# A change to a kernel

A Trainium2 kernel in Tile. Each change is traced through the code before it is run; then its result is given, and at the end why.

## The inputs

From the reference program:

~~~python
D_MODEL = 1024
BATCH = 1
SEQ = 1024
DEPTH = 1
MEM_LEN = 256
HEAD_DIM = 64
MIX_WIDTH = D_MODEL
DA_WIDTH = MIX_WIDTH // 2
SB_WIDTH = MIX_WIDTH - DA_WIDTH
DA_HEADS = DA_WIDTH // (2 * HEAD_DIM)
DA_V = 2 * HEAD_DIM
SB_HEADS = SB_WIDTH // HEAD_DIM
DA_Q_COLS = DA_HEADS * 2 * HEAD_DIM
DA_K_COLS = DA_HEADS * 2 * HEAD_DIM
DA_V_COLS = DA_HEADS * DA_V
SB_COLS = SB_HEADS * HEAD_DIM
IN_COLS = DA_Q_COLS + DA_K_COLS + DA_V_COLS + 3 * SB_COLS
ROT_DIM = HEAD_DIM // 4
ROPE_THETA = 500000.0
X_HEADS = 4
X_HEAD_DIM = D_MODEL // X_HEADS
D_FF = 4 * D_MODEL
Q_BLOCK = 128
EPS = 1e-6
MIX_WIDTH_2 = D_MODEL
ATTN_WIDTH = MIX_WIDTH_2 // 2
ATTN_Q_HEADS = ATTN_WIDTH // HEAD_DIM
ATTN_KV_HEADS = 2
KV_WIDTH = ATTN_KV_HEADS * HEAD_DIM
WINDOW = 128
ATTN_BLOCK = 128
RWKV_WIDTH = MIX_WIDTH_2 // 4
RWKV_HEADS = RWKV_WIDTH // HEAD_DIM
DECAY_LORA = 64
ICLR_LORA = 64
RWKV_LN_EPS = 64e-5
GLA_VAL_WIDTH = MIX_WIDTH_2 // 4
GLA_HEADS = 4
GLA_KEY_WIDTH = GLA_VAL_WIDTH // 2
def setup_inputs(seed=0):
    out = dict(first_inputs(seed))
    for name, value in second_inputs(seed + 1).items():
        if name != "x":
            out[name + "_2"] = value
    return out
def setup_inputs(seed=0):
    import zlib
    import numpy as np
    out = dict(_drawn_inputs(seed))
    spreads = {}
    factors = {'lambda_k1': 3.172,
     'lambda_q2': 3.367,
     'g_subln': 4.938,
     'g_cross': 8.0,
     'g_mem': 8.0,
     'g_mlp': 3.213,
     'norm_post_2': 4.094,
     'attn_sinks_2': 8.0,
     'rwkv_mu_w_2': 8.0,
     'rwkv_mu_a_2': 3.406,
     'rwkv_w2_2': 2.9,
     'rwkv_a0_2': 7.812,
     'rwkv_k_k_2': 11.116,
     'rwkv_k_a_2': 4.223,
     'rwkv_ln_w_2': 5.723,
     'rwkv_ln_b_2': 36.663,
     'gla_gk_b_2': 4.56,
     'gla_norm_w_2': 7.051}
    for name, (base, spread) in spreads.items():
        noise = np.random.default_rng([zlib.crc32(name.encode()), seed]).standard_normal(out[name].shape)
        drawn = base * np.exp(spread * noise) if base else spread * noise
        out[name] = __import__('jax').numpy.asarray(drawn.astype(out[name].dtype))
    for name, factor in factors.items():
        out[name] = (out[name] * factor).astype(out[name].dtype)
    return out
~~~

## The kernel

This version passes the check below. Parts that the changes do not touch are left out, as marked.

~~~python
import math
from contextlib import ExitStack
import numpy as np
import concourse.bass as bass
import concourse.tile as tile
from concourse import mybir
from concourse.bacc import Bacc
from concourse.bass_utils import run_bass_kernel_spmd
F32 = mybir.dt.float32
F32R = mybir.dt.float32r
BF16 = mybir.dt.bfloat16
I32 = mybir.dt.int32
# ... lines 13 to 16 left out
DRAM = bass.MemoryType.DRAM
P = 128
D = 1024
T = 1024
KT = D // P
CH = 512
NB = T // P
MEM = 256
HD = 64
# ... lines 26 to 39 left out
def prep(a):
# ... lines 41 to 75 left out
    hd = lambda c, h: w2[:, c + HD * h : c + HD * (h + 1)]
    pair = lambda c, h: np.concatenate([hd(c, h), hd(c, h + 4)], 1)
# ... lines 78 to 112 left out
    gm = [g[:, (np.arange(P) >> l) & 1 == 1] for l, g in enumerate(gm)]
# ... lines 114 to 117 left out
def chain(*gens):
    for g in gens:
        yield from g
def weave(main, fill, ratio, flush=True):
    got = 0.0
    for cost in main:
        got += cost * ratio if cost > 0 else -cost
        while got > 0:
            x = next(fill, None)
            if not x:
                break
            got -= abs(x)
    if flush:
        for _ in fill:
            pass
# ... lines 133 to 140 left out
class K:
# ... lines 142 to 160 left out
    def split(s, hi, lo, src, scale=None, eng=None):
# ... lines 162 to 227 left out
    def wpiece(s, pool, src, tag, n, kts, fix=None, k0=0):
        st = s.tl(s.wp, [P, kts, n], "stg")
# ... lines 230 to 233 left out
        for _ in range(2):
            p, t = pool, tag
            if tag is None:
                p, t = (s.wp, "wh") if s.turn % (8 + s.BUFS["wv"]) < 8 else (pool, "wv")
# ... lines 238 to 304 left out
    def g_start(s, at, xp, w_src, res, vsrc, beside):
# ... lines 306 to 313 left out
        wp = []
        for kt in range(KT):
            if kt == 2:
                s.consts_b()
            if kt % 2 == 0 and kt > 0:
                wp.append(s.wpiece(at, w_src[:, kt : kt + 2, :], None, 256, 2))
            st = s.tl(s.wk, [P, T + 1], "pw")
            for c in range(2):
                cs = slice(c * CH, (c + 1) * CH)
                s.nc.sync.dma_start(st[:, cs], A["xT"][kt * P : (kt + 1) * P, cs])
                if kt == c == 0:
                    wp.append(s.wpiece(at, w_src[:, 0:2, :], None, 256, 2))
# ... lines 326 to 333 left out
            wh, wl = [z[:, kt % 2, :] for z in wp[-1]]
# ... lines 335 to 340 left out
        def more(n):
            for _ in range(n):
                next(beside, None)
# ... lines 344 to 425 left out
    def g_sb_qk(s, at, w, res):
        wh, wl = w
        for c in range(2):
            ps = s.ps()
            yield from s.g_proj_F(c, wh, wl, slice(0, P), ps)
            res["q"].append(s.stack_q(at, ps))
            ps = s.ps()
            yield from s.g_proj_F(c, wh, wl, slice(P, 2 * P), ps)
# ... lines 434 to 436 left out
    def g_sb_v(s, at, w, vs):
        wh, wl = w
        vs[:] = [s.tl(at, [P, NB, P], "v") for _ in range(2)]
        for b in range(NB):
            ps = s.ps()
            yield from s.g_proj_T(b, wh, wl, 256, ps[:, :256])
# ... lines 443 to 493 left out
        hi, lo = (s.tl(pool, [P, KT, CH], "act", F32R) for _ in range(2))
# ... lines 495 to 505 left out
        for mt in range(8):
# ... lines 507 to 517 left out
    def g_df_proj(s, at, w, res):
        nc = s.nc
        V = nc.vector
        wh, wl = w
        for c in range(2):
            u = s.tl(at, [P, 4, 256], "u")
            for b in range(4):
                blk = c * 4 + b
                ps = s.ps()
                yield from s.g_proj_T(blk, wh, wl, 256, ps[:, :256])
                while b == 0 and s.pend:
                    yield from s.pend.pop(0)()
# ... lines 530 to 551 left out
    def df_units(s, hd, res, v):
# ... lines 553 to 555 left out
        def unit(i):
# ... lines 557 to 608 left out
            def d(o):
# ... lines 610 to 614 left out
                s.put_y(hd, i // 4, y)
# ... lines 616 to 622 left out
    def g_units(s, units, tail, each=0):
        lag = s.LAG
        for k, un in enumerate(units):
            if each and each[k] > 0:
                yield -each[k]
            tail.append([0, un])
            for e in list(tail):
                un_ = e[1]
                for z, stg in enumerate(un_):
# ... lines 632 to 635 left out
                if e[0] > lag[len(un_) - 1]:
                    tail.remove(e)
    def g_drain(s, tail):
        lag = s.LAG
        while tail:
            for e in list(tail):
                for z, stg in enumerate(e[1]):
# ... lines 643 to 646 left out
                if e[0] > lag[len(e[1]) - 1]:
                    tail.remove(e)
    def mix(s):
        tc = s.tc
        xp = s.xp
        with tc.tile_pool(name="at", bufs=2, reuse_waits="tile") as at, tc.tile_pool(name="wk", bufs=2, reuse_waits="tile") as s.wk, tc.tile_pool(
            name="tb", bufs=1, reuse_waits="tile"
        ) as tb, tc.tile_pool(name="smA", bufs=4, reuse_waits="tile") as s.sm:
# ... lines 655 to 665 left out
            def fill(n, out):
                for _ in range(n):
# ... lines 668 to 671 left out
                    if kind == "v":
                        yield from s.g_sb_v(at, w, vs[idx])
                    else:
                        res = {"q": [], "k": []}
                        out.append((kind, idx, res))
                        yield from (s.g_sb_qk if kind == "s" else s.g_df_proj)(at, w, res)
# ... lines 678 to 687 left out
            tail = []
            s.ydf = None
            s.LAG = (0, 2, 4, 5)
            while out:
                kind, idx, res = out.pop(0)
# ... lines 693 to 705 left out
                weave(s.g_units(units, tail, each), more, (ratio - sum(each)) / total)
            s.ydf = s.get_halves(xp, s.yd, 0, ((3, 0), (3, 1)) if s.LAG[3] > 4 else ((3, 1),))
            for _ in s.g_drain(tail):
                pass
            s.LAG = K.LAG
    def g_wout_sb(s, at, xp):
# ... lines 712 to 715 left out
        while s.pend:
            yield from s.pend.pop(0)()
# ... lines 718 to 722 left out
        yield from s.g_half(at, None, s.A["w_out"], 4, ysb, evac)
# ... lines 724 to 751 left out
            def f(st, k0):
                z = st[:, :, half * HD : half * HD + HD]
                mu = s.v2(name)[:, k0 : k0 + 4, None].to_broadcast([P, 4, HD])
                s.nc.gpsimd.tensor_tensor(z, z, mu, ALU.mult)
# ... lines 756 to 765 left out
    def wload_next(s):
        s.wnext = None
        if s.wlist:
            src, n, kts, parts, fix = s.wlist.pop(0)
# ... lines 770 to 777 left out
    def wout_df(s, n, mem):
        def evac(mt, c, ps):
            s.add_h(mt, c, ps)
            s.h_done(n, mt, c)
            if c == 0:
                next(mem, None)
        for _ in s.g_half(None, None, None, 0, s.ydf, evac):
# ... lines 785 to 856 left out
        for mt in range(8):
# ... lines 858 to 876 left out
        for _ in range(2):
# ... lines 878 to 888 left out
    def x_units(s, qp, hd, q, r16):
        nc = s.nc
        V = nc.vector
        def chunk(c):
            u = {}
            def a(b):
# ... lines 895 to 899 left out
                for m in range(2):
                    kk = s.kx[:, 2 * hd + m]
# ... lines 902 to 920 left out
            def pv():
                for dv in range(2):
                    ps = s.ps()
                    cols = slice(hd * MEM + dv * P, hd * MEM + (dv + 1) * P)
                    for m in range(2):
                        s.mm3(ps, s.vx[:, m, 0, cols], s.vx[:, m, 1, cols], *u["t"][m], m == 0, m == 1)
                    row = 2 * hd + dv
# ... lines 928 to 938 left out
    def cross(s, n, pools):
# ... lines 940 to 943 left out
        with s.tc.tile_pool(name="qp", bufs=2, reuse_waits="tile") as qp:
# ... lines 945 to 947 left out
            tail = []
            s.oh = None
            for hd in range(4):
                q = res
                res = []
                units = s.x_units(qp, hd, q, r16)
                if hd < 3:
                    weave(s.g_units(units, tail), s.g_xq(qp, n, res), 1.1 * 41500 / 21000)
                else:
# ... lines 957 to 962 left out
                    weave(
                        s.g_units(units, tail), s.g_half(None, None, None, 0, o0, s.add_h), 41500 / 21000
                    )
                    for _ in s.g_drain(tail):
# ... lines 967 to 971 left out
        for _ in s.g_half(None, None, None, 4, s.oh, evac):
            pass
        return n2
    def mlp(s, n, done):
        nc, A = s.nc, s.A
        V = nc.vector
        with s.tc.tile_pool(name="ml", bufs=2, reuse_waits="tile") as ml, s.tc.tile_pool(name="adp", bufs=1, reuse_waits="tile") as s.adp:
            ada = s.g_ada()
            R = ml.tile([P, T], F32, name="Rm", bufs=1)
            for g in range(4):
# ... lines 982 to 999 left out
                for mt in range(8):
                    wh, wl = s.wget()
                    for c in range(2):
                        held.append(up(mt, c))
                        if g or mt > 1:
                            next(ada, None)
# ... lines 1006 to 1013 left out
                        while held:
                            act(*held.pop(0))
                for cs in ((0, 1),) if g < 3 else ((0,), (1,)):
                    for mt in range(8):
                        wh, wl = s.wget()
                        for c in cs:
                            down(mt, c)
                            if g < 2:
                                next(ada, None)
# ... lines 1023 to 1032 left out
    def fin_done(s, mt, c):
# ... lines 1034 to 1036 left out
        s.nc.sync.dma_start(s.hd[mt * P : (mt + 1) * P, c * CH : (c + 1) * CH], hh)
# ... lines 1038 to 1069 left out
    def build(s, out):
        tc, nc = s.tc, s.nc
        with tc.tile_pool(name="cst", bufs=1) as s.cst, tc.tile_pool(
            name="psp", bufs=8, space=PSUM
        ) as s.psp, tc.tile_pool(name="drm", bufs=1, space=DRAM) as drm, tc.tile_pool(name="xp", bufs=4, reuse_waits="tile") as s.xp:
            s.yd = drm.tile([D, T], F32, name="yd")
            s.od = drm.tile([D, T], F32, name="od")
            s.hd = drm.tile([D, T], F32, name="hd")
            s.zd = drm.tile([D, CH], F32, name="zd")
            s.cd = drm.tile([1, D], F32, name="cd")
            s.pd = drm.tile([15 * P, T], F32, name="pd")
            s.bd = drm.tile([2 * P, T], F32, name="bd")
            s.rkd = drm.tile([2, 2, P, 40 * HD], F32, name="rkd")
            s.turn = 0
            s.consts()
            with tc.tile_pool(name="wp", bufs=2, reuse_waits="tile") as s.wp:
                s.mix()
                s.tail_pools(out)
    def tail_pools(s, out):
        tc = s.tc
        wp = s.wp
        if True:
            with tc.tile_pool(name="xq", bufs=4, reuse_waits="tile") as s.xq, tc.tile_pool(
                name="wk2", bufs=2, reuse_waits="tile"
            ) as s.wk, tc.tile_pool(name="smB", bufs=4, reuse_waits="tile") as s.sm:
                n = s.prep_norm(1, [s.xq] * 4)
                s.wstart(wp)
                with tc.tile_pool(name="mm", bufs=1, reuse_waits="tile") as mp:
                    mem = s.g_mem(mp)
                    s.wout_df(n, mem)
                    for _ in mem:
                        pass
                    s.mem_kv(n)
                n = s.cross(n, [s.xp, s.xp, s.xq, s.xq])
                s.fin_init()
                def done(mt, c):
                    s.fin_done(mt, c)
                    if c == 1 and mt == 1:
                        s.fin_stats(0)
                    if c == 1 and mt == 2:
                        hi, lo = (s.tl(s.xp, [P, KT, CH], "act", F32R) for _ in range(2))
                        s.fin_input(0, hi, lo, s.wk)
                s.mlp(n, done)
                s.lo_eng = s.nc.gpsimd
                pre = [s.p2a_mm(0)]
                s.fin_stats(1)
                pre.append(s.p2a_mm(0))
            s.block2(wp, pre, out)
    def block2(s, wp, pre, out):
        tc, nc = s.tc, s.nc
        with tc.tile_pool(name="b2", bufs=1, reuse_waits="tile") as b2, tc.tile_pool(name="wk3", bufs=2, reuse_waits="tile") as s.wk, tc.tile_pool(
            name="smC", bufs=4, reuse_waits="tile"
        ) as s.sm:
            s.vt = b2.tile([P, NB, 400], F32, name="vt")
            s.b2_consts(b2)
            with tc.tile_pool(name="lo", bufs=1, reuse_waits="tile") as s.lop:
                with tc.tile_pool(name="wt", bufs=1, reuse_waits="tile") as wt:
                    with tc.tile_pool(name="pp", bufs=2, reuse_waits="tile") as pp:
                        vt = s.vt_load(wt, wp)
                        def beside(m):
                            if m == 1:
                                hi = s.tl(s.xp, [P, KT, CH], "act", F32R)
                                lo = s.lop.tile([P, KT, CH], F32R, tag="lo1", name="lo1")
                                s.slow = s.fin_steps(1, hi, lo, s.wk)
                            for _ in range(2 if m >= 2 else 0):
                                next(vt, None)
                            if m == 7:
                                for _ in vt:
                                    pass
                        for _ in chain(s.g_p2a(pp, 0, pre, beside), s.g_vt()):
                            pass
                rest = s.g_p2b(1)
                weave(
                    chain(s.g_rwkv(0), s.g_gla(0)), chain(s.g_p2b(0), s.take(rest, s.K0)),
                    0.25
                )
                with tc.tile_pool(name="pp", bufs=2, reuse_waits="tile") as pp:
                    weave(
                        s.g_window0(), chain(s.g_p2a(pp, 1), s.take(rest, s.K1)),
                        0.9
                    )
# ... lines 1151 to 1163 stand in the diff
        n = len(s.wlist) - n
        while len(s.wlist) > n:
            yield next(gen)
    def pooled(gen, name):
        def g(s, c):
            with s.tc.tile_pool(name=name, bufs=1, reuse_waits="tile") as pool:
                yield from gen(s, pool, c)
        return g
    AG, AQ, AK, RG, GG, GQ, GK = 0, 4, 8, 9, 11, 13, 14
    def b2_consts(s, b2):
        nc, A = s.nc, s.A
        V = nc.vector
        s.b64 = b2.tile([P, P], F32, name="b64")
        nc.sync.dma_start(s.b64, A["c_b64"])
        s.rst = b2.tile([P, CH], F32, name="rst")
        nc.sync.dma_start(s.rst, A["c_rst"])
        s.lo2 = b2.tile([P, 256], F32, name="lo2")
        nc.sync.dma_start(s.lo2, A["lo2"])
        s.rkb = b2.tile([P, 2, P], F32, name="rkb")
        for pr in range(2):
            V.tensor_scalar(s.rkb[:, pr, :], s.b64, s.v2("rk", pr), None, ALU.mult)
        s.omu = b2.tile([P, 8], F32, name="omu")
        V.tensor_scalar(s.omu[:, 0:6], s.v2("mu"), -1.0, 1.0, ALU.mult, ALU.add)
        V.tensor_scalar(s.omu[:, 6:8], s.v2("ka"), -1.0, 1.0, ALU.mult, ALU.add)
        s.hv = b2.tile([P, 9], F32, name="hv")
        for z, nm in enumerate(("w0", "a0", "lnw", "lnb")):
            V.tensor_scalar(s.hv[:, 2 * z : 2 * z + 2], s.v2(nm), 0.5, None, ALU.mult)
        V.tensor_scalar(s.hv[:, 8:9], s.v2("gnw"), 0.5, None, ALU.mult)
        s.b15 = b2.tile([P, 1], F32, name="b15")
        V.memset(s.b15, 15 * math.log(2.0))
        s.last = b2.tile([P, 8], F32, name="last")
        V.memset(s.last, 0.0)
        s.lend = b2.tile([P, 2, 16], F32, name="lend")
        s.lref = b2.tile([P, 2, 16], F32, name="lref")
        s.rm = b2.tile([P, 2, HD], F32, name="rm")
        nc.sync.dma_start(s.rm, A["c_rm"])
        s.i64 = b2.tile([P, HD], F32, name="i64")
        nc.sync.dma_start(s.i64, A["c_i64"])
        s.S2 = b2.tile([P, 2, HD], F32, name="S2")
        V.memset(s.S2, 0.0)
        s.gb = b2.tile([P, CH], F32, name="gb")
        s.h4 = b2.tile([P, 4], F32, name="h4")
        nc.sync.dma_start(s.h4, A["c_h4"])
        s.gk2 = b2.tile([16, P], F32, name="gk2")
        nc.sync.dma_start(s.gk2, A["gk2"])
        s.SG = b2.tile([P, 256], F32, name="SG0")
        V.memset(s.SG, 0.0)
    def put_rows(s, d, row, c, t):
        s.nc.sync.dma_start(d[row * P : (row + 1) * P, c * CH : (c + 1) * CH], t)
    def get_rows(s, t, d, row, c):
        s.nc.sync.dma_start(t, d[row * P : (row + 1) * P, c * CH : (c + 1) * CH])
    def vt_load(s, wt, wp):
        s.vtw = []
        for k in range(KT):
            st = s.tl(wp, [P, 4, P], "stg").rearrange("p a b -> p (a b)")[:, :400]
            s.nc.sync.dma_start(st, s.A["w2t"][:, k, :])
            hl = [wt.tile([P, 400], F32R, name=s.nm("wt4")) for _ in range(2)]
            s.split(hl[0], hl[1], st)
            s.vtw.append(hl)
            yield
    def g_vt(s):
        wh, wl = (lambda kt: s.vtw[kt][0]), (lambda kt: s.vtw[kt][1])
        for b in range(NB):
            ps = s.ps()
            for i, cost in enumerate(s.g_proj_T(b, wh, wl, 400, ps[:, :400])):
                if s.steps and i % 3 == 0:
                    s.steps.pop(0)()
                if s.slow and i % 4 == 0:
                    s.slow.pop(0)()
                yield cost
            s.nc.scalar.activation(s.vt[:, b, :], ps[:, :400], AF.Copy)
    def p2a_mm(s, c):
        wh, wl = s.wget()
        ps = s.ps()
        for _ in s.g_proj_F(c, wh, wl, slice(0, None), ps):
            pass
        return ps
    def g_p2a(s, pp, c, pre=(), beside=None):
        nc, A = s.nc, s.A
        V = nc.vector
# ... lines 1244 to 1247 left out
        for m in range(8):
            if m < len(pre):
                ps = pre[m]
            else:
                wh, wl = s.wget()
                ps = s.ps()
                for i, cost in enumerate(s.g_proj_F(c, wh, wl, every, ps)):
                    if steps and (8 * m + i) % 3 == 0:
                        steps.pop(0)()
                    if s.slow and i == 0:
                        s.slow.pop(0)()
# ... lines 1259 to 1286 left out
            steps += prep.pop(0)
# ... lines 1288 to 1339 left out
            x["pb"] = s.ps()
            mm(x["pb"], s.rkb[:, pr, :], m["r"], start=True, stop=True)
            V.tensor_tensor(x["kk"], x["kk"], x["n"], ALU.mult)
            V.tensor_tensor(x["RK"][:, :, 1, :], q3(x["kp"]), q3(x["e3"]), ALU.mult)
        def f11():
            V.scalar_tensor_tensor(x["RK"][:, :, 3, :], q3(x["kk"]), -1.0, q3(x["e2"]), ALU.mult, ALU.mult)
            V.tensor_tensor(x["a"], x["kk"], x["a"], ALU.mult)
        def f12():
            V.tensor_tensor(x["RK"][:, :, 0, :], q3(x["a"]), q3(x["e3"]), ALU.mult)
            act(x["RK"][:, :, 4, :], q3(m["v"]), AF.Copy)
            V.tensor_tensor(m["v"], x["pb"], m["v"], ALU.mult)
        def f13():
            s.nc.sync.dma_start(s.rkd[c, pr], x["RK"].rearrange("p j s t -> p (j s t)"))
            s.put_rows(s.bd, pr, c, m["v"])
        return [[f0, f1, f2, f3, f4, f5, f6, f7, f8], [f9, f10, f11], [f12, f13]]
    P2B = [(17, "silu", RG), (18, "silu", RG + 1), (15, "copy", GQ), (16, "copy", GK)]
    P2B += [(19, "silu", GG), (20, "silu", GG + 1), (0, "copy", AK)]
    P2B += [(z, "copy", z + 3) for z in range(1, 5)] + [(z, "silu", z - 5) for z in range(5, 9)]
    YR = [4, 5, 6, 7, 0, 1, 2, 3]
    def g_p2b(s, c):
        nc = s.nc
        for n, (m, kind, row) in enumerate(s.P2B):
            if c == 1 and n == 8:
                h, l = [], []
                s.y0 = s.g_rows(s.YR, 0, None, h, l), h, l
            if c == 1 and n >= 8:
                for _ in range(2):
                    next(s.y0[0], None)
            wh, wl = s.wget()
            ps = s.ps()
            for i, cost in enumerate(s.g_proj_F(c, wh, wl, slice(0, None), ps)):
                if s.steps and i % 2:
                    s.steps.pop(0)()
                yield cost
            t = s.tl(s.wk, [P, CH], "t2")
            if kind == "silu":
                nc.scalar.activation(t, ps, AF.Tanh, scale=0.5)
                nc.vector.scalar_tensor_tensor(t, t, 1.0, ps, ALU.add, ALU.mult)
            else:
                nc.scalar.activation(t, ps, AF.Copy)
            s.put_rows(s.pd, row, c, t)
    def win_load(s, mx, c):
        nc = s.nc
        sink = mx.tile([P, 8], F32, name="sink")
        s.nc.sync.dma_start(sink, s.A["sink"])
        kst = [mx.tile([P, P + CH], F32R, name=s.nm("k2")) for _ in range(4)]
        q8 = s.tl(s.xp, [P, KT, CH], "act", F32R)
        st = [mx.tile([P, 2, CH], F32, tag="wp", name=s.nm("ws"), bufs=3) for _ in range(3)]
        t = [st[i // 2][:, i % 2, :] for i in range(6)]
        if c == 1:
            s.nc.sync.dma_start(t[5][:, :P], s.pd[s.AK * P : (s.AK + 1) * P, c * CH - P : c * CH])
        s.get_rows(t[4], s.pd, s.AK, c)
        for h in range(4):
            s.get_rows(t[h], s.pd, s.AQ + h, c)
        yield 0
        if c == 1:
            s.stack_k(mx, t[5][:, :P], [k[:, :P] for k in kst])
        s.stack_k(mx, t[4], [k[:, P:] for k in kst])
        yield 0
        qst = []
        for h in range(4):
            qst.append(s.stack_q(mx, t[h], [q8[:, 2 * h, :], q8[:, 2 * h + 1, :]]))
            yield 0
        s.win = mx, sink, kst, qst
    def g_window(s, c):
        one = s.go
        bias = one[:, 0:4, :].rearrange("p a (h w) -> p (a h) w", w=2 * P)
        s.nc.sync.dma_start(bias, s.A["c_bias"])
        mx, sink, kst, qst = s.win
        yield from s.g_gla_out(mx, c)
        if c == 1:
            t = s.lop.tile([P, KT, CH], F32R, tag="lo1", name=s.nm("ya"))
            s.ya = s.y_rows([4, 5, 6, 7], 1, [t, t])
        tail = []
        first = [(2500, 2150)[c], (3130, 2500)[c]] + [0] * 6
        yield from s.g_units(s.w_units(mx, c, qst, kst, bias, sink, one), tail, first)
        yield from s.g_drain(tail)
    def g_window0(s):
        with s.tc.tile_pool(name="mx", bufs=1, reuse_waits="tile") as mx:
            for _ in s.win_load(mx, 0):
# ... lines 1420 to 1427 stand in the diff
                next(w, None)
# ... lines 1429 to 1435 stand in the diff
        mm = nc.tensor.matmul
        st = {"n": 0}
        def unit(b, g):
            u = {}
            nk = 1 if b == 0 else 2
            w = nk * P
            k0 = (b - 4 * c) * P + (P if b == 0 else 0)
            bs = bias[:, 4 * g : 4 * g + 4, 2 * P - w :]
            ga = slice(64 * g, 64 * g + 64)
            def a():
                p = u["p"] = wn.tile([P, 4, 2 * P], F32, tag="wp", name=s.nm("wp"), bufs=3)
                t = s.sm.tile([P, 6, 4], F32, tag="wt", name=s.nm("wt"))
                for z in range(2):
                    ps = s.ps([P, 2, 2 * P])
                    for y in range(2):
                        q = qst[2 * z + y][g][:, (b % 4) * P : (b % 4 + 1) * P]
                        mm(ps[:, y, :w], q, kst[g][:, k0 : k0 + w], start=True, stop=False)
                        mm(ps[:, y, :w], q, kst[2 + g][:, k0 : k0 + w], start=False, stop=True)
                    pz = p[:, 2 * z : 2 * z + 2, :w]
                    V.scalar_tensor_tensor(pz, ps[:, :, :w], 0.125, bs[:, 2 * z : 2 * z + 2, :], ALU.mult, ALU.add)
                    V.tensor_reduce(t[:, 0, 2 * z : 2 * z + 2], pz, AX.X, ALU.max)
                sk = sink[:, 4 * g : 4 * g + 4]
                V.tensor_tensor(t[:, 1, :], t[:, 0, :], sk, ALU.max)
                V.tensor_tensor(t[:, 2, :], sk, t[:, 1, :], ALU.subtract)
                V.tensor_scalar(t[:, 1, :], t[:, 1, :], -1.0, None, ALU.mult)
                nc.scalar.activation(t[:, 2, :], t[:, 2, :], AF.Exp)
                for h in range(4):
                    nc.scalar.activation(
                        p[:, h, :w], p[:, h, :w], AF.Exp, bias=t[:, 1, h : h + 1], accum_out=t[:, 3, h : h + 1]
                    )
                V.tensor_tensor(t[:, 3, :], t[:, 3, :], t[:, 2, :], ALU.add)
                V.reciprocal(t[:, 4, :], t[:, 3, :])
                for h in range(2):
                    nc.scalar.activation(p[:, h, :w], p[:, h, :w], AF.Copy, scale=t[:, 4, h : h + 1])
                nc.gpsimd.tensor_tensor(
                    p[:, 2:4, :w], p[:, 2:4, :w], t[:, 4, 2:4, None].to_broadcast([P, 2, w]), ALU.mult
                )
            def tr():
                u["t"] = []
                if g == 0:
                    sg = st[("sg", b)] = s.tl(s.wk, [P, 4, P], "t2")
                    s.nc.sync.dma_start(
                        sg, s.pd[0:512, b * P : (b + 1) * P].rearrange("(h p) t -> p h t", p=P)
                    )
                for z in range(nk):
                    ps = s.ps()
                    for h in range(4):
                        nc.tensor.transpose(ps[:, h * P : (h + 1) * P], u["p"][:, h, z * P : (z + 1) * P], s.ident)
                    t = one[:, 4 + st["n"] % 4, :]
                    st["n"] += 1
                    nc.scalar.activation(t, ps, AF.Copy)
                    u["t"].append(t)
            def pv():
                po = s.ps()
                for z in range(nk):
                    mm(po, s.vt[:, b - nk + 1 + z, 256:384], u["t"][z], start=z == 0, stop=z == nk - 1)
                sg = y = st[("sg", b)]
                V.scalar_tensor_tensor(
                    y[ga], po[ga].rearrange("p (h t) -> p h t", t=P), 0.5, sg[ga], ALU.mult, ALU.mult
                )
                if g == 1:
                    del st[("sg", b)]
# ... lines 1498 to 1503 stand in the diff
                        )
            return [(a, -3000), (tr, 872), (pv, 1200)]
        return [unit(b, g) for b in range(4 * c, 4 * c + 4) for g in range(2)]
    def _rwkv(s, rp, c):
        nc = s.nc
        V = nc.vector
        mm = nc.tensor.matmul
        act = nc.scalar.activation
        XT = rp.tile([P, 8, 2, 2, 3, HD], F32, name="XT")
        one = s.tl(s.xp, [P, KT * CH], "act")
        U = one[0:64, 0:2048].rearrange("p (u t) -> p u t", t=HD)
        iA, iT = [one[0:64, z : z + 1024].rearrange("p (u t) -> p u t", t=32) for z in (2048, 3072)]
        src = s.rkd[c].rearrange("r p (j s t) -> p r j s t", s=5, t=HD)
        dec = rp.tile([P, 2, 9], F32, name="dec")
        j0 = 8 * c
        V.tensor_copy(dec[:, :, 0:1], s.lref[:, :, j0 : j0 + 1])
        V.tensor_copy(dec[:, :, 8:9], s.lend[:, :, j0 + 7 : j0 + 8])
        V.tensor_tensor(dec[:, :, 1:8], s.lend[:, :, j0 : j0 + 7], s.lref[:, :, j0 + 1 : j0 + 8], ALU.add)
        act(dec, dec, AF.Exp)
        st = {"S": rp.tile([P, 2, HD], F32, tag="S", name=s.nm("S"), bufs=2)}
        V.tensor_tensor(st["S"], s.S2, dec[:, :, 0:1].to_broadcast([P, 2, HD]), ALU.mult)
        def load(jj, lo, tag):
            t = rp.tile([P, 2, 2, 4 if lo == 0 else 3, HD], F32, tag=tag, name=s.nm(tag), bufs=2)
            for pr in range(2):
                s.nc.sync.dma_start(t[:, pr], src[:, pr, 2 * jj : 2 * jj + 2, lo : lo + t.shape[3], :])
            return t
        u = lambda j, pr, h: 4 * j + 2 * pr + h
        def s1(jj, t):
            bt = s.ps([P, 2, 2, P])
            at = [s.ps([P, 2, 2, P]) for _ in range(2)]
            for k in range(2):
                for pr in range(2):
                    nc.tensor.transpose(bt[:, k, pr, :], t[:, pr, k, 0:2, :].rearrange("p s t -> p (s t)"), s.ident)
            for k in range(2):
                for pr in range(2):
                    for h in range(2):
                        a = slice(64 * h, 64 * h + 64)
                        v = t[a, pr, k].rearrange("p s t -> p (s t)")
                        mm(at[h][:, k, pr, :], v[:, 0:P], v[:, P : 2 * P], start=True, stop=True)
            xs = XT[:, 2 * jj : 2 * jj + 2]
            for pr in range(2):
                act(xs[:, :, pr, :, 2, :], bt[:, :, pr, :].rearrange("p k (h t) -> p k h t", t=HD), AF.Copy)
            for h in range(2):
                for k in range(2):
                    V.tensor_tensor(
                        xs[:, k, :, h, 0:2, :], at[h][:, k].rearrange("p r (s t) -> p r s t", t=HD),
                        s.rm[:, None, :, :].to_broadcast([P, 2, 2, HD]), ALU.mult,
                    )
        XU = XT.rearrange("p j r h s t -> p (j r h) s t")
        s2 = {}
        def s2a(jj, t):
            x = s2[jj] = {"t": t}
            av = x["av"] = rp.tile([64, 8, 2, HD], F32, tag="AV", name=s.nm("AV"), bufs=2)
            wt = x["wt"] = rp.tile([P, 8, 2, HD], F32, tag="WT", name=s.nm("WT"), bufs=2)
            ps = s.ps([P, 2, 2, P])
            for k in range(2):
                for pr in range(2):
                    nc.tensor.transpose(ps[:, k, pr, :], t[:, pr, k, 1:3, :].rearrange("p s t -> p (s t)"), s.ident)
            pv = ps.rearrange("p k r (h t) -> p (k r h) t", t=HD)
            act(av[:, :, 0, :], pv[0:64], AF.Copy)
            act(wt[64:128, :, 1, :], pv[64:128], AF.Copy)
        def s2a_(jj):
            x = s2[jj]
            av, wt = x["av"], x["wt"]
            pa = s.ps([P, 8, HD])
            for i in range(8):
                mm(pa[0:64, i, :], XU[64:128, 8 * jj + i, 1, :], wt[64:128, i, 1, :], start=True, stop=True)
            act(av[:, :, 1, :], pa[0:64], AF.Copy)
        def s2b(jj):
            x = s2[jj]
            av, wt, t = x["av"], x["wt"], x["t"]
            for z in range(2):
                pw = s.ps([P, 4, 2, HD])
                for i in range(4):
                    k = 4 * z + i
                    mm(
                        pw[0:64, i].rearrange("p s t -> p (s t)"), U[:, 8 * jj + k, :],
                        av[:, k].rearrange("p s t -> p (s t)"), start=True, stop=True,
                    )
                act(wt[0:64, 4 * z : 4 * z + 4], pw[0:64], AF.Copy)
# ... lines 1584 to 1660 left out
        def out(pr):
            y = st["yf"][pr]
            bo, sg = s.tl(s.wk, [P, CH], "t2"), s.tl(s.wk, [P, CH], "t2")
            s.get_rows(bo, s.bd, pr, c)
            s.get_rows(sg, s.pd, s.RG + pr, c)
# ... lines 1666 to 1675 left out
        t2 = [load(0, 2, "rk2"), load(1, 2, "rk2")]
        yield from s.g_gate(c)
# ... lines 1678 to 1780 left out
    def _gla(s, gp, c):
# ... lines 1782 to 1797 left out
        s.get_rows(q, s.pd, s.GQ, c)
        s.get_rows(k, s.pd, s.GK, c)
# ... lines 1800 to 1829 left out
        def rows(l):
# ... lines 1831 to 1833 left out
            for hd in range(4):
                a = slice(32 * hd, 32 * hd + 32)
                o = qd[l % 2][a, :, hd, :].rearrange("p b (n h) -> p b n h", h=h)
                w = lambda t: t[a].rearrange("p (b n z h) -> p b n z h", b=4, z=2, h=h)[:, :, :, 1, :]
                (V if hd < 2 else G).tensor_tensor(o, w(xs[l]), w(q), ALU.mult)
# ... lines 1839 to 1852 left out
        for l in range(10):
# ... lines 1854 to 1856 left out
            if l == 0:
                dg = diag()
                yield next(dg)
            if l == 1:
                yield next(dg)
# ... lines 1862 to 1905 left out
        for z in range(2):
            ps = s.ps()
            for i in range(4):
                sl = slice(i * P, (i + 1) * P)
                mm(ps[:, sl], Ss[i][:, z * P : (z + 1) * P], ed[:, sl], start=True, stop=False)
                for h in range(2):
                    hd = 2 * z + h
                    mm(
                        ps[64 * h : 64 * h + 64, sl], s.vt[:, 4 * c + i, 64 * hd : 64 * hd + 64], AT[:, i, hd, :],
# ... lines 1915 to 1922 left out
    def g_gla_out(s, pool, c):
# ... lines 1924 to 1926 left out
        es, sg, rb = [pool.tile([P, 2, CH], F32, tag="wp", name=s.nm("go"), bufs=3) for _ in range(3)]
# ... lines 1928 to 1933 left out
        for z, e in enumerate(es):
# ... lines 1935 to 1939 left out
        for z in range(2):
            s.get_rows(sg[z], s.pd, s.GG + z, c)
            V.scalar_tensor_tensor(o[z], o[z], s.hv[:, 8:9], sg[z], ALU.mult, ALU.mult)
        yield -8000
        for z in range(2):
            ps = s.ps()
            for i in range(4):
                mm(ps[:, i * P : (i + 1) * P], rb[:, i, z, :], s.ident, start=True, stop=True)
            V.tensor_tensor(o[z], o[z], ps, ALU.mult)
            s.put_rows(s.yd, 6 + z, c, o[z])
            yield 872
    def y_rows(s, *a):
        hi, lo = g = [], []
        for _ in s.g_rows(*a, hi, lo):
            pass
        return g
    def g_rows(s, rows, c, t, hi, lo):
        n = len(rows)
        if t is None:
            t = [s.tl(s.xp, [P, KT, CH], "act", F32R) for _ in range(n // 4)] * (8 // n)
        for i, k in enumerate(rows):
            st = s.tl(s.wk, [P, CH], "t2")
            s.get_rows(st, s.yd, k, c)
            hi.append(t[0][:, i, :])
            lo.append(t[1][:, i + 8 - n, :])
            s.split(hi[i], lo[i], st)
            yield
    def g_wout2(s, b2):
        nc = s.nc
        rows = s.YR
        for _ in s.y0[0]:
            pass
        yh, yl = s.y0[1:]
        acc = s.zacc = b2.tile([P, CH], F32, name="zacc")
        for mt in range(8):
            wh, wl = s.wget()
            ps = s.ps()
            for i, kt in enumerate(rows):
                s.mm3(ps, wh(kt), wl(kt), yh[i], yl[i], i == 0, i == KT - 1)
                yield 648
            z = s.tl(s.wk, [P, CH], "t2")
            nc.scalar.activation(z, ps, AF.Copy)
            s.put_rows(s.zd, mt, 0, z)
            s.sumsq(acc, ps, mt == 0)
    def g_wout2a(s, beside):
        nc = s.nc
        while s.ya is None:
            yield 0
        yh, yl = s.ya
        s.z1 = s.tl(s.xp, [P, KT, CH], "act")
        for mt in range(8):
            wh, wl = s.wget()
            ps = s.ps()
            for i in range(4):
                s.mm3(ps, wh(i), wl(i), yh[i], yl[i], i == 0, i == 3)
                yield 648
                if i % 2 or mt == 0:
                    next(beside, None)
            nc.scalar.activation(s.z1[:, mt, :], ps, AF.Copy)
        for _ in beside:
            pass
    def g_final0(s, b2, out):
        nc = s.nc
        V = nc.vector
        r = s.sm.tile([P, 4], F32, tag="rz", name=s.nm("rz"))
        yield
        s.rsq(r, s.sums(s.zacc), 1.0 / D, EPS)
        RF = s.rst
        s.bcast(RF, s.rf[:, 0:4])
        yield
        RZ = s.zacc
        s.bcast(RZ, r)
        for mt in range(KT):
            h, z = s.tl(s.wk, [P, CH], "t2"), s.tl(s.wk, [P, CH], "t2")
            s.get_rows(h, s.hd, mt, 0)
            s.get_rows(z, s.zd, mt, 0)
            V.scalar_tensor_tensor(h, h, s.gv[:, 4, mt : mt + 1], RF, ALU.mult, ALU.mult)
            yield
            V.scalar_tensor_tensor(z, z, s.GP[:, mt : mt + 1], RZ, ALU.mult, ALU.mult)
            nc.gpsimd.tensor_tensor(z, z, h, ALU.add)
# ... lines 2020 to 2030 stand in the diff
            wb.append([
                fp.tile([P, 4, P], F32R, name=s.nm("wb")) if mt < 4 else s.tl(wp, [P, 4, P], "wh", F32R)
                for _ in range(2)
            ])
# ... lines 2035 to 2046 stand in the diff
        acc = fp.tile([P, CH], F32, name="facc")
        sq = [fp.tile([P, H], F32, name=s.nm("fsq")) for _ in range(2)]
        RZ = fp.tile([P, H], F32, name="RZ1")
        r = [s.sm.tile([P, 2], F32, tag="rz1", name=s.nm("rz1")) for _ in range(2)]
        z1 = s.z1
        o3 = out.rearrange("(k p) t -> p k t", p=P)
        def tok(z):
            return slice(z * H, (z + 1) * H)
        def stats(z):
            ps = s.ps()
            for b in range(2):
                sl = slice(z * H + b * P, z * H + (b + 1) * P)
                for i, t in enumerate((acc[:, sl], *[q[:, b * P : (b + 1) * P] for q in sq])):
                    nc.tensor.matmul(ps[:, b : b + 1], t, s.ones, start=i == 0, stop=i == 2)
            s.rsq(r[z], ps[:, :2], 1.0 / D, EPS)
        def last(z, k, rz):
            a = z1[:, 2 * k : 2 * k + 2, tok(z)]
            if k < 3:
                V.tensor_tensor(a, a, rz[:, None, :].to_broadcast([P, 2, H]), ALU.mult)
            else:
                for i in range(2):
                    V.scalar_tensor_tensor(a[:, i, :], a[:, i, :], s.GP[:, 6 + i : 7 + i], rz, ALU.mult, ALU.mult)
# ... lines 2069 to 2074 stand in the diff
                    s.mm3(
                        ps[:, :H], wb[mt][0][:, i, :], wb[mt][1][:, i, :], yh[i][:, tok(z)], yl[i][:, tok(z)],
                        i == 0, i == 3,
                    )
                a = z1[:, mt, tok(z)]
                V.tensor_tensor(a, ps[:, :H], a, ALU.add)
                if mt > 5:
                    nc.scalar.activation(sq[mt - 6], a, AF.Square)
                else:
                    s.sumsq(acc[:, tok(z)], a, mt == 0)
                    nc.scalar.activation(a, a, AF.Copy, scale=s.GP[:, mt : mt + 1])
                if z == 0:
                    if mt + 3 < KT:
                        wload(mt + 3)
                    V.scalar_tensor_tensor(
                        hs[:, mt, :], hs[:, mt, :], s.gv[:, 4, mt : mt + 1], RF, ALU.mult, ALU.mult
                    )
                elif mt == 2:
                    stats(0)
                elif mt == 3:
# ... lines 2095 to 2100 stand in the diff
        rz = s.ps()[:, :H]
        s.bcast(None, r[1], 2, rz)
        for k in range(4):
            last(1, k, rz)
    g_rwkv, g_gla = pooled(_rwkv, "rp"), pooled(_gla, "gp")
def kernel(**inputs):
    a = {k: np.asarray(v) for k, v in inputs.items()}
    arrays = prep(a)
    nc = Bacc("TRN2", target_bir_lowering=False, num_devices=1)
    A = {}
    for name, v in arrays.items():
        A[name] = nc.dram_tensor(name, v.shape, mybir.dt.from_np(v.dtype), kind="ExternalInput").ap()
    out = nc.dram_tensor("out", (D, T), F32, kind="ExternalOutput").ap()
    with tile.TileContext(nc, schedule_with_timeline_sim=True) as tc:
        K(tc, A).build(out)
    r = run_bass_kernel_spmd(nc, [arrays], core_ids=[0])
    return np.ascontiguousarray(r.results[0]["out"].T).reshape(1, T, D)
~~~

## The check

Each version is built for the chip and then run in the instruction-level simulator with its race detector on. The run must end, and the outputs must be finite and agree with the reference within bounds. A version can fail by a data race, a semaphore race, a deadlock, NaN or inf, wrong values, a read of memory that it has not written, or a refusal by the build. The simulator fills memory that was never written with NaN and refuses most reads of bytes that still belong to an earlier tile. Tile gives a tile its slot at its first write; tiles of one tag take their slots in the order in which the code first writes them, while other ready work may be reordered; a deadlock over slots is found when the kernel is built. The race detector takes semaphore waits and drains, with what follows from them, as order. Queue order serves between TensorE's matmuls and transposes, except in the row-tile case below; on another engine it does not order a compute instruction's write after an earlier compute instruction's read, whatever the distance. It also counts as data races, when nothing orders them, two engines on one PSUM bank and 32-partition quadrant, reads included; two matmuls from different row tiles of one tiling mode into one bank and quadrant; and two Pool instructions in which different Q7 cores both read or both write the same 16 partitions, the cores being counted from each operand's start partition. A wait on an engine's compute instruction covers its earlier compute instructions. Most reads of SBUF or PSUM bytes last written under another tensor's name are refused, padding included.

## Change 1, to the kernel above

~~~diff
--- before.py
+++ after.py
@@ -1151,13 +1151,12 @@
                     while s.steps:
                         s.steps.pop(0)()
                 tp = ExitStack()
-                def tail():
-                    yield from s.g_tail(tp.enter_context(tc.tile_pool(name="tp", bufs=1, reuse_waits="tile")))
-                main = chain(s.g_rwkv(1), tail())
-                rest = chain(rest, s.g_wout2(b2), s.g_wout2a(s.g_final0(b2, out)))
-                weave(main, rest, 0.28, False)
-                with tp, tc.tile_pool(name="fp", bufs=1, reuse_waits="tile") as fp:
-                    s.finish(fp, wp, out, rest)
+                pool = lambda n: tp.enter_context(tc.tile_pool(name=n, bufs=1, reuse_waits="tile"))
+                fin = s.g_finish(pool, wp, out)
+                main = chain(s.g_rwkv(1), s.g_tail(pool, lambda: next(fin)))
+                rest = chain(rest, s.g_wout2(b2), s.g_wout2a(s.g_final0(b2, out)), fin)
+                with tp:
+                    weave(main, rest, 0.28)
     def take(s, gen, n):
         if n == 0:
             return
@@ -1420,8 +1419,10 @@
                 pass
             yield -2000
             yield from s.g_window(0)
-    def g_tail(s, tp):
+    def g_tail(s, pool, ready):
+        tp = pool("tp")
         s.yw = tp.tile([P, KT, CH], F32R, name="yw")
+        s.blocks = 0
         w = s.win_load(tp, 1)
         for i, x in enumerate(s.g_gla(1)):
             if i >= 12:
@@ -1429,7 +1430,11 @@
             yield x
         for _ in w:
             pass
-        yield from s.g_window(1)
+        ready()
+        for x in s.g_window(1):
+            if s.todo:
+                s.todo.pop(0)()
+            yield x
     def w_units(s, wn, c, qst, kst, bias, sink, one):
         nc = s.nc
         V = nc.vector
@@ -1498,6 +1503,7 @@
                     if c == 1:
                         ts = slice((b - 4) * P, (b - 3) * P)
                         s.split(s.yw[:, 0:4, ts], s.yw[:, 4:8, ts], y)
+                        s.blocks += 1
                     else:
                         s.nc.sync.dma_start(
                             s.yd[0:512, b * P : (b + 1) * P].rearrange("(h p) t -> p h t", p=P), y
@@ -2020,11 +2026,11 @@
             s.put_rows(out, mt, 0, z)
             yield
     GL = ((1, 3), (0, 2))
-    def finish(s, fp, wp, out, rest):
-        nc = s.nc
+    def g_finish(s, pool, wp, out):
+        nc = s.nc
+        fp = pool("fp")
         V, G = nc.vector, nc.gpsimd
         wb = []
-        hs = s.lop.tile([P, KT, CH], F32, tag="lo1", name="fh")
         def wload(mt):
             st = s.tl(wp, [P, 4, P], "stg")
             s.nc.sync.dma_start(st, s.A["w2o"][mt, :, 0:4, :])
@@ -2035,12 +2041,15 @@
             s.split(*wb[mt], st)
         yh, yl = [[s.yw[:, 4 * z + i, :] for i in range(4)] for z in range(2)]
         todo = [lambda mt=mt: wload(mt) for mt in range(3)]
-        todo += [lambda mt=mt: s.get_rows(hs[:, mt, :], s.hd, mt, 1) for mt in range(KT)]
-        for i, _ in enumerate(rest):
-            if i % 2 and todo:
-                todo.pop(0)()
-        for f in todo:
-            f()
+        s.todo = todo
+        yield 0
+        hs = s.lop.tile([P, KT, CH], F32, tag="lo1", name="fh")
+        for mt in range(KT):
+            s.get_rows(hs[:, mt, :], s.hd, mt, 1)
+        while s.blocks < 2:
+            yield 0
+        while todo:
+            todo.pop(0)()
         RF = fp.tile([P, CH], F32, name="RF1")
         s.bcast(RF, s.rf[:, 4:8])
         H = CH // 2
@@ -2069,6 +2078,8 @@
             (G if k in s.GL[z] else V).tensor_tensor(a, a, hs[:, 2 * k : 2 * k + 2, tok(z)], ALU.add)
             s.nc.sync.dma_start(o3[:, 2 * k : 2 * k + 2, CH + z * H : CH + (z + 1) * H], a)
         for z in range(2):
+            while s.blocks < 2 + 2 * z:
+                yield 0
             for mt in range(KT):
                 ps = s.ps()
                 for i in range(4):
@@ -2095,6 +2106,7 @@
                     s.bcast(RZ, r[0], 2)
                 elif mt in (4, 6):
                     last(0, mt // 2 - 2, RZ)
+                yield 1440
         stats(1)
         for k in (2, 3):
             last(0, k, RZ)
~~~

### Trace

1. The hunks in order.
 - Driver: `tail()` and `finish` go. One `tp` ExitStack receives both pools, `fin` joins the end of the filler chain, and `weave` now flushes.
 - `g_tail`: opens "tp", sets `s.blocks = 0`, calls `ready()` after `g_gla(1)`, and pops `s.todo` during `g_window(1)`.
 - `w_units.pv`: `s.blocks += 1` after the split into `s.yw`.
 - `g_finish`: opens "fp" itself. `hs` (tag "lo1" of `s.lop`, one buffer) is made later, `todo` holds only three `wload`s, and the eight `hs` loads come after the first `yield 0`.
 - The `z` loop gains a wait on `s.blocks`, and the `mt` loop gains `yield 1440`.

2. Start of `fin`. Could the filler start it before `s.yw` exists? The chain reaches `fin` only after `g_wout2a`, which spins on `while s.ya is None: yield 0`. `s.ya` for this half is set inside `g_window(1)`, at `s.ya = s.y_rows([4, 5, 6, 7], 1, [t, t])`. `ready()` runs before `g_window(1)` and performs `next(fin)`. That first step opens "fp", builds `yh, yl` from `s.yw` (made at the top of `g_tail`), sets `s.todo` and stops at `yield 0`. The chain later resumes after that yield. The initial None of `s.ya` is in a line left out, but the same spin stood before the change. `ready()` is called from `main`, while `weave` is not inside the filler, so no generator is re-entered.

3. Nesting of pools. `g_rwkv(1)` closes "rp" before `g_tail` starts, then "tp" opens. `g_gla(1)` opens "gp" above "tp" and closes it when exhausted. `ready()` comes after that loop, so "fp" lands directly above "tp". Neither `g_window` nor the rest of the chain opens a pool. `with tp` closes "fp", then "tp". The stack is last in, first out.

4. "fp" is now open while `g_window(1)` still asks "tp" for tiles. Does a tile requested from a lower pool under an open upper one fail? Window tiles carry tag "wp", bufs=3, at 128 x 1024 floats, the size `win_load` already requested under that tag. The passing code also takes `zacc` from `b2` in `g_wout2` while later pools are open. "tp" and "fp" were also live together before, so no new peak of space follows. Some `g_gla_out` lines are left out, but late requests are handled.

5. `weave` with zero yields. In `x = next(fill, None)`, a zero leads to `break`, so `main` continues. If `fin` spins on `s.blocks < 2`, the loop does not run for ever. At the flush, `main` is exhausted. Block count by hand: for c = 1, `b` runs 4 to 7 and each block increments once, under `g == 1`, so s.blocks ends at 4. The thresholds are 2 for z = 0 and 4 for z = 1. The flush therefore meets no endless spin.

6. Data behind the thresholds. Block b = 4 writes columns 0:128 of `s.yw`, b = 5 writes 128:256, b = 6 256:384 and b = 7 384:512. `tok(0)` is 0:256 and `tok(1)` is 256:512. `g_units` advances units in list order with equal lags, so the count reaches 2 only after b = 4 and b = 5 were split. The increment stands after `s.split`, so the writes precede the matmul reads in program order and Tile adds the waits. The ranges agree exactly.

7. `wload` order. `todo` holds mt 0, 1, 2. `g_tail` pops one per trip of `g_window(1)`, and `while todo` drains any remainder in order before the z loop. At z = 0, mt = 0 `wload(3)` follows, and at mt = 4 `wload(7)`. `wb[mt]` therefore always exists: mt = 3 is appended at trip 0, mt = 7 at trip 4. The z = 1 pass reuses all eight.

8. Slots of `wload`. "stg" is now shared in time with the weight stream of `g_wout2`. Can a staging slot wait on something emitted later? Each "stg" tile is released by its own `s.split` in the same call. The six early destinations are "fp" tiles with their own names, whose bytes at most wait on earlier "gp" users. For mt 4 to 7, eight "wh" tiles are taken and kept to z = 1. The test `s.turn % (8 + s.BUFS["wv"]) < 8` indicates eight "wh" slots. These are taken only inside `fin`, after the last `wget` consumer in `g_wout2a` was emitted, so every release they need is earlier. The window does not use "wh". No cycle forms.

9. `hs` and "lo1". The one slot holds `ya`, written by `y_rows` and read by `g_wout2a`. Could the `hs` DMA take the slot before `ya` is used, or wait on a later reader? `hs` is first written after `g_wout2a` has ended, so all `ya` writers and readers are already emitted and the release is complete. In the changed order this is stricter than before. The DMAs may stall the sync queue behind those matmuls, but the matmuls do not depend on any DMA emitted after them. All eight rows are loaded before `hs[:, mt, :]` is scaled. `s.hd` columns 512:1024 were written by `fin_done`.

10. Names read in `fin` after the yield. `z1 = s.z1` is evaluated after `g_wout2a` assigned it and filled rows 0 to 7 by `nc.scalar.activation(s.z1[:, mt, :], ps, AF.Copy)`. `s.rf[:, 4:8]` comes from `fin_stats(1)`. `acc`, `sq` and `RZ` are fresh "fp" tiles whose writers are unchanged, and `sumsq(..., mt == 0)` starts each half.

11. PSUM when `fin` interleaves with window units. Does a bank stay held across a yield? In the `mt` loop of `fin` each `ps` is written by `mm3`, read by `V.tensor_tensor(a, ps[:, :H], a, ALU.add)` and finished before `yield 1440`. Units evacuate theirs within `a`, `tr` and `pv`. The final `rz` is taken with no yield after it. The Trainium skill warns that two engines on one bank and quadrant collide, with no arbitration by the chip. The tiles are separate, each padded to a bank, and Tile orders accesses within one, so that closes.

12. Rotating `s.wk` tiles. `sg` under "t2" is held from `tr` of g = 0 to `pv` of g = 1. Might `fin` want a slot while these are held? Its printed lines take no "t2". `sumsq` is left out. `g_final0` already draws two "t2" tiles per step beside the same window. A scratch tile inside `sumsq` would be released within its call. A residual doubt stays, since the buffer counts are not printed.

13. Pool-engine neighbours. `last` uses full 128-partition operands from partition 0, as do the `wload` operands (those of `split` are whole tiles). The 32-partition Pool operations of `_gla` end before `ready()`. The Trainium skill warns that successive Pool instructions do not synchronise the Q7 cores. With equal start partitions each core keeps its own 16, so nothing crosses.

14. Weighing. The riskiest new access is the matmul read of `s.yw[:, :, tok(z)]` while the window still writes later blocks. It is closed by `while s.blocks < 2 + 2 * z` with the increment after the split. The "lo1" handover from `ya` to `hs` is closed by the position of `hs` after `g_wout2a`. No certain fault was found. Slot pressure in the left-out `sumsq` and the buffer table is the only remaining opening. The forecast is that the version passes.

Verdict before the run: it passes the check (chance of passing: 83 in 100).

### Result

The version passed the check. It also gave the right result on a Trainium2 chip.

## Why change 1 passed

A near version deadlocked:

~~~text
DeadlockException: Deadlock detected!
Tile ya_3721_20590 (needed by I-20593, InstActivation from kernel.py::164) is waiting for a slot of tag 'lo1' of pool 'lo' (bufs=1); all of that tag's slots are held by fh_20430.
Tile stg_3800_21026 (needed by I-21027, InstDMACopy from kernel.py::230) is waiting for a slot of tag 'stg' of pool 'wp' (bufs=3); all of that tag's slots are held by stg_3767_20847, stg_3780_20921, stg_3794_20998.
[cut]
~~~

From that version to this one:

~~~diff
--- before.py
+++ after.py
@@ -2032,5 +2032,4 @@
         V, G = nc.vector, nc.gpsimd
         wb = []
-        hs = s.lop.tile([P, KT, CH], F32, tag="lo1", name="fh")
         def wload(mt):
             st = s.tl(wp, [P, 4, P], "stg")
@@ -2043,7 +2042,9 @@
         yh, yl = [[s.yw[:, 4 * z + i, :] for i in range(4)] for z in range(2)]
         todo = [lambda mt=mt: wload(mt) for mt in range(3)]
-        todo += [lambda mt=mt: s.get_rows(hs[:, mt, :], s.hd, mt, 1) for mt in range(KT)]
         s.todo = todo
         yield 0
+        hs = s.lop.tile([P, KT, CH], F32, tag="lo1", name="fh")
+        for mt in range(KT):
+            s.get_rows(hs[:, mt, :], s.hd, mt, 1)
         while s.blocks < 2:
             yield 0
~~~

The place most open to breakage is the single "lo1" slot that `ya` and `fh` share. `s.ya = s.y_rows(...)` is reached only after `yield from s.g_gla_out(mx, c)`. In the near version the eight `hs` loads were in `todo`, behind three `wload`s, and `g_tail` pops one entry per yield of `g_window(1)`, `g_gla_out` included. The message shows the outcome: `ya_3721_20590` waits for 'lo1' (bufs=1), held by `fh_20430`.

`fh` cannot be released. Its readers, the scaling of `hs[:, mt, :]` and `last`, come in the `z` loop and behind it, all after `g_wout2a`, which spins until `s.ya` is set and multiplies `yh, yl = s.ya`. So `fh` waits on `ya`, and `ya` on `fh`. The stg line is likely a consequence: staged weights wait behind stalled matmuls.

Here `hs` and its loads follow the first `yield 0`. `ready()` stops at that yield, and `fin` resumes only after `g_wout2a` ends, so `ya` is written first. The former `finish` popped its loads only after `main` had ended. The deciding rule, slot at first write in code order, comes from the check's description; the message agrees with it. The near version's deadlock was found by Tile, so no program reached a chip.

The trace in hindsight. The forecast was right. Step 9 decided it: it asked whether `hs` could take the slot before `ya` and closed that with the place of `hs` after `g_wout2a`. Recounted: six early "fp" destinations, eight "wh" tiles for mt 4 to 7, `wload(7)` at mt = 4, a final block count of 4, columns 0:256 and 256:512. Step 2 rested on the unprinted start value of `s.ya`, step 8 on an inferred "wh" slot count, step 12 on the unseen `sumsq`, step 13 on the unseen body of `split`. The pass settles the slot doubts of steps 8 and 12 for this build, and the checker's view of step 13.

To carry over. When deferred loads become interleaved with another generator, compare the first writes of tiles sharing a one-buffer tag, and check that the earlier tile's last reader does not depend on the later tile.
